# A change to a kernel

A Trainium2 kernel in raw Bass. Each change is traced through the code before it is run; then its result is given, and at the end why.

## The inputs

From the reference program:

~~~python
D_MODEL = 1024
BATCH = 1
SEQ = 512
DEPTH = 1
N_HEADS = 8
HEAD_DIM = D_MODEL // (2 * N_HEADS)
V_DIM = 2 * HEAD_DIM
ATT_QK_WIDTH = N_HEADS * 2 * HEAD_DIM
ATT_V_WIDTH = N_HEADS * V_DIM
ROPE_DIM = HEAD_DIM // 4
ROPE_THETA = 500000.0
Q_BLOCK = 128
POOL_WINDOWS = (2, 4, 8, 16)
N_POOL_GROUPS = 4
POOL_GROUP_IN = 128
POOL_WIDTH = N_POOL_GROUPS * POOL_GROUP_IN
POOL_GROUP_OUT = D_MODEL // N_POOL_GROUPS
N_BRANCHES = 2
D_FF = 4 * D_MODEL
IN_WIDTH = 2 * ATT_QK_WIDTH + ATT_V_WIDTH + POOL_WIDTH + N_BRANCHES * D_MODEL
RMS_EPS = 1e-6
SB_HEADS = 8
SB_HEAD_DIM = 64
SB_WIDTH = SB_HEADS * SB_HEAD_DIM
CONV_WIDTH = D_MODEL // 2
CONV_K = 3
MEM_LEN = 256
MEM_HEADS = 4
MEM_HEAD_DIM = D_MODEL // MEM_HEADS
FFN_HIDDEN = -(-8 * D_MODEL // (3 * 256)) * 256
EPS = 1e-6
IN_SPLITS = (SB_WIDTH, SB_WIDTH, SB_WIDTH, CONV_WIDTH, CONV_WIDTH, CONV_WIDTH, D_MODEL, D_MODEL)
IN_WIDTH_2 = sum(IN_SPLITS)
_drawn_inputs = setup_inputs
def setup_inputs(seed=0):
    out = dict(first_inputs(seed))
    for name, value in second_inputs(seed + 1).items():
        if name != "x":
            out[name + "_2"] = value
    return out
def setup_inputs(seed=0):
    import zlib
    import numpy as np
    out = dict(_drawn_inputs(seed))
    spreads = {}
    factors = {'lam_k1': 3.373,
     'lam_q2': 3.578,
     'subln_g': 5.017,
     'norm_mem_q_2': 8.0,
     'norm_mem_kv_2': 7.405,
     'norm_ffn_2': 8.0}
    for name, (base, spread) in spreads.items():
        noise = np.random.default_rng([zlib.crc32(name.encode()), seed]).standard_normal(out[name].shape)
        drawn = base * np.exp(spread * noise) if base else spread * noise
        out[name] = __import__('jax').numpy.asarray(drawn.astype(out[name].dtype))
    for name, factor in factors.items():
        out[name] = (out[name] * factor).astype(out[name].dtype)
    return out
~~~

## The kernel

This version passes the check below. Parts that the changes do not touch are left out, as marked.

~~~python
import math
from contextlib import ExitStack
import numpy as np
import concourse.bass as bass
from concourse import mybir
F32 = mybir.dt.float32
F32R = mybir.dt.float32r
I32 = mybir.dt.int32
ALU = mybir.AluOpType
ACT = mybir.ActivationFunctionType
AX = mybir.AxisListType.X
P = 128
S = 512
# ... lines 14 to 26 left out
MEM = 256
# ... lines 28 to 35 left out
NRAW, NW = 3, 3
# ... lines 37 to 44 left out
SPARE = -1
# ... lines 46 to 66 left out
DIRECT = 6
SLOTS, AHEAD = 10, 6
SUM_AT, ADDED, EARLY = (0, 1, 2, 5), 1, 7
PLACES = (0, 3, 1, 2, 0, 2, 0, 1)
# ... lines 71 to 78 stand in the diff
WIDTHS = (FIRST, S - FIRST)
ADDS = (("mlp", 7), ("c1", 7), ("c2", 7), *(("attn", k) for k in range(1, 8)))
ROWS = 2
def plan():
    u = [("va0", 0, 512), ("va", (0, 0), 512)]
    u += [("va", (h, kp), 1024) for h in range(2) for kp in range(4) if (h, kp) != (0, 0)]
    for kind, i in HEADS_A:
        u.append((kind, i, 256 if kind == "wp" else 1024))
    u += [("wo", n, 1024) for n in range(8)]
    def up(q):
# ... lines 89 to 91 left out
    def sevens(p0, p1):
        return [("su", (p, j), S) for p in range(p0, p1) for j in range(7)]
    u += up(0) + down(0) + sevens(MID_FIRST, 12) + down(1) + sevens(12, 16)
    u += [("dn", 8 * q + n, 1024) for n, q in LAST_DOWN]
    u += [("vb", (0, kp), 1024) for kp in range(4)]
    u += [(name, p, 1024) for name, p in PAIRS_B]
    for n in range(2):
# ... lines 99 to 105 stand in the diff
    u += [("qm", n, 1024) for n in range(8)]
    u += [("vm", (1, kp), 1024) for kp in range(4)]
# ... lines 108 to 124 left out
class Places:
# ... lines 126 to 128 left out
        wide, half, cycle, raw = 0, 0, (), 0
# ... lines 130 to 163 left out
    def seven_loads(self, v, p):
        side, key = p % 2, MID + p
        behind = self.pair_held[side]
        sums = ("sums", key, None, max(behind, self.plain_held[3]) if side == 0 else behind)
# ... lines 168 to 173 left out
class Order:
    def __init__(self):
        self.steps, self.units = [], plan()
        self.places = Places(self.units)
        self.unit_of, self.turn_of, self.freed_by = {}, {}, []
        self.clock, self.jobs = 0, {}
        self.taken, self.split, self.settled, self.loaded = 0, 0, 0, 0
        self.items = tail()
# ... lines 182 to 187 stand in the diff
        self.build()
    def put(self, *step):
        assert step[0] != "diff_hi" or step[1] == 0 or ("wp", step[1] - 1, 1) in self.emitted
        self.steps.append(step)
        self.emitted.add(step)
# ... lines 193 to 201 left out
        while step not in self.emitted and not any(step in steps for steps in self.chains):
# ... lines 203 to 207 left out
        assert step in self.emitted, step
    def later(self, n, *step, first=False):
        at = self.jobs.setdefault(self.clock + n, [])
        at.insert(0 if first else len(at), step)
    def tick(self):
        self.clock += 1
        for step in self.jobs.pop(self.clock - 1, ()):
            if step[0] == "chain":
                self.chains.append(step[1])
            else:
                self.put(*step)
        self.one_of_chains()
        if sum(len(steps) for steps in self.chains) > BACKLOG:
            self.one_of_chains()
# ... lines 222 to 226 left out
        for q, (name, n, part, _) in enumerate(self.items):
# ... lines 228 to 330 left out
    def item(self, name, n, part):
        q, first = self.item_of[name, n, part], self.item_of["st", DIRECT, 0]
# ... lines 333 to 338 left out
        for part in range(2):
            self.tick()
            self.put("item", self.item(name, n, part), g)
    def take(self, name, i, ahead=NW):
        u = self.taken
        assert self.units[u][:2] == (name, i), (self.units[u], name, i)
        self.split_to(u, ahead)
        self.taken += 1
        return u
    def bank(self, step):
        self.freed_by.append(step)
        self.turn_of[step] = len(self.freed_by) - 1
# ... lines 351 to 378 left out
    def v_gemm(self, name, half, n_tok, between, ahead=(NW,) * 4):
# ... lines 380 to 428 left out
        for n, tick in enumerate((0, 1, 3)):
# ... lines 430 to 466 left out
    def rotate(self, p):
# ... lines 468 to 473 left out
        else:
            kinds = ("rot_raw", "rot_shuf", "rot_sin", "rot_add", "rot_hi", "rot_lo", "rot_out")
            for n, kind in enumerate(kinds):
                self.later(2 + n, kind, p)
    def heads_a(self):
        done, gated = {}, {}
        for n, (kind, i) in enumerate(HEADS_A):
# ... lines 481 to 555 left out
    def up(self, f):
# ... lines 557 to 583 left out
        for kt in range(4):
# ... lines 585 to 601 left out
    def mlp(self):
# ... lines 603 to 612 left out
        self.down(1)
# ... lines 614 to 619 stand in the diff
            o = start + t * PACE_B - self.clock
# ... lines 621 to 626 left out
    def block_b(self):
# ... lines 628 to 655 left out
        def gates(n):
            for w in range(2):
                self.gemm(("sa", "sb")[w], n, ("gate_b", n, w))
                self.later(0, "gate_b", n, w)
        def branch(n, w):
            self.gemm(("ba", "bb")[w], n, ("branch", n, w))
            self.put("branch", n, w)
        for n in range(2):
# ... lines 664 to 684 stand in the diff
            self.put("sq", "mq", n)
# ... lines 686 to 707 left out
        step = ("residual", "om", 0)
# ... lines 709 to 714 left out
        step = ("residual", "om", 1)
        g1 = self.bank(step)
# ... lines 717 to 735 left out
        step = ("res_half", n, half)
# ... lines 737 to 745 left out
    def pair(self, f):
# ... lines 747 to 807 left out
    def tally(self, *kinds, each=1, but=()):
        n, at = 0, {}
        for step in self.steps:
            if step[0] in kinds and step not in but:
                n += each
                at[step] = n
        return at
    def before(self, *kinds):
        prev, at = None, {}
        for step in self.steps:
# ... lines 818 to 821 left out
def program(nc, a, out):
    order = Order()
# ... lines 824 to 831 stand in the diff
        def sb(name, shape, dt=F32):
# ... lines 833 to 841 left out
        T = sb("T", [P, 8, S])
        F = sb("F", [P, 3, S])
        RB = sb("RB", [P, S])
        XGh, XGl = sb("XGh", [P, 8, S], F32R), sb("XGl", [P, 8, S], F32R)
        MGh, MGl = sb("MGh", [P, 8, S], F32R), sb("MGl", [P, 8, S], F32R)
        Vh, Vl = sb("Vh", [P, 8, S], F32R), sb("Vl", [P, 8, S], F32R)
        QK = sb("QK", [P, 2, 8, S], F32R)
# ... lines 849 to 852 left out
        MSK = sb("MSK", [P, S])
# ... lines 854 to 856 left out
        G = pb("G", [P, 2, S])
        SC = pb("SC", [P, 2, S])
        TP = pb("TP", [P, 2, S])
        O = pb("O", [P, S])
        M = pb("M", [P, S])
        OM = (O, M)
# ... lines 863 to 878 left out
        QMh = QK[:, 0, 0:4, :].rearrange("p a (b m) -> p (a b) m", b=2)
        QMl = QK[:, 1, 0:4, :].rearrange("p a (b m) -> p (a b) m", b=2)
        Z = [T[:, 4, 0:MEM], T[:, 4, MEM:S], T[:, 5, 0:MEM], T[:, 5, MEM:S], T[:, 6, 0:MEM], T[:, 6, MEM:S]]
        SCm = SC[:, :, :].rearrange("p a (b m) -> p (a b) m", b=2)
# ... lines 883 to 889 stand in the diff
            return {6: COS, 7: X[:, 2, :]}.get(h, (X[:, 2, :], RB[:, :])[h % 2])
# ... lines 891 to 945 left out
        ONEF = ONE[:, :].bitcast(F32)
# ... lines 947 to 954 stand in the diff
        ONE_OUT, W_LESS = F[:, 2, 0:HALF_S], F[:, 2, HALF_S:S]
        T_SUM = (F[:, 0, :], F[:, 1, :])
        def raw_tile(third):
            return RAW[:, third, :] if third < NRAW else T[:, 4:6, :].rearrange("p a s -> p (a s)")
# ... lines 959 to 964 stand in the diff
            return (QK[:, 0, 7, :], QK[:, 1, 7, :]) if v is None else (Vh[:, v, :], Vl[:, v, :])
        STAT = {"attn": (F[:, 0, :], (F[:, 1, :], F[:, 2, :], T[:, 3, :], T[:, 4, :])), "mlp": (F[:, 0, :], (F[:, 1, :], F[:, 2, :])),
                "c1": (F[:, 0, :], (F[:, 1, :], T[:, 3, :])), "c2": (T[:, 0, :], (T[:, 1, :], T[:, 2, :])),
# ... lines 968 to 979 left out
        w_hi, w_lo, unit_done = sem("w_hi"), sem("w_lo"), sem("unit_done")
# ... lines 981 to 983 left out
        g_moved = sem("g_moved")
        MOVED = tally("gate", "pool_in", "conv_u", "gate_b")
# ... lines 986 to 997 left out
        sum_done, ms_done, r_exp, r_done = sem("sum_done"), sem("ms_done"), sem("r_exp"), sem("r_done")
        NRM = tally("norm", "norm2", "norm2b", "norm_half")
        SUM, n = {}, 0
        for step in steps:
# ... lines 1002 to 1038 left out
        o_sq, ss_done, ss_ln, rs_done, op_done, eps_set = (sem(n) for n in (
# ... lines 1040 to 1046 left out
        for step in steps:
# ... lines 1048 to 1060 left out
        sb_done, sb_masked, sb_fail, sb_win = sem("sb_done"), sem("sb_masked"), sem("sb_fail"), sem("sb_win")
# ... lines 1062 to 1064 left out
        tb_done, wtb_hi, wtb_lo = sem("tb_done"), sem("wtb_hi"), sem("wtb_lo")
        TB = tally("turn_b", each=2)
        pvb_done, ob_hi, ob_lo = sem("pvb_done"), sem("ob_hi"), sem("ob_lo")
        PVB = tally("pv_b", each=2)
        mb_sum, mb_hi, mb_lo = sem("mb_sum"), sem("mb_hi"), sem("mb_lo")
        MB = tally("merge_b")
# ... lines 1071 to 1085 left out
        SUMMED = tally("tile_sum")
        X_LOAD = 32
# ... lines 1088 to 1094 stand in the diff
        for i, (name, _, third, _) in enumerate(fetches):
            if name not in ("sums", "b22"):
                n[third] += 1
                RAW_LOADS[name, fetches[i][1]] = n[third]
        def taken(name, n, part=1):
            return item_of[name, n, part] + 1
        def seven_done(f, j):
            return (unit_done, unit("su", (f - MID, j))) if f >= MID else (i_done, taken("st", f, j))
        def rounded(f, j):
            if f >= MID:
# ... lines 1105 to 1110 stand in the diff
        fh_done, fh_sq, fh_acc, out_done = sem("fh_done"), sem("fh_sq"), sem("fh_acc"), sem("out_done")
        HALF, ACCH = tally("sq_half"), tally("sq_half", but=[("sq_half", 7, 0), ("sq_half", 7, 1)])
        OUT = tally("out")
# ... lines 1114 to 1118 left out
        def unit(name, i):
            return unit_at[name, i] + 1
# ... lines 1121 to 1124 left out
        def _(e):
            cst = a["cst"]
            for step in steps:
# ... lines 1128 to 1132 left out
                elif kind == "load" and places.loads[arg[0]][0] != "unit":
                    name, f, third, behind = places.loads[arg[0]]
                    gate_w, more = pair_source(f)
                    b = b_tiles(f)
                    if name == "sums" and f == MID + MID_FIRST:
# ... lines 1138 to 1143 stand in the diff
                    if name == "sums":
                        e.dma_start(b["t3"], more[:, 0:S]).then_inc(d_b12[f % 2], 16)
# ... lines 1146 to 1235 left out
                elif kind == "rot_out":
# ... lines 1237 to 1239 left out
                    for j in range(2 if p == 0 else 4):
                        sl = slot(2 * p + j // 2, j % 2)
                        e.dma_start(QK[ROT, :, sl, :].bitcast(F32), T[32 * j:32 * j + 32, 1:3, :]).then_inc(d_rout, 16)
                elif kind == "mask_b":
                    e.wait_ge(sa_max, 2 * SA["scores_a", 7, 0])
                    e.wait_ge(prep_dve, PREP_DVE["a_lo", 0, 3])
# ... lines 1246 to 1252 stand in the diff
                    e.wait_ge(out_done, OUT[step])
# ... lines 1254 to 1256 left out
        def _(e):
# ... lines 1258 to 1317 left out
            def chunks(u, g, k0, k1):
                name, i, width = units[u]
                dst = SC[:, 0, :] if g == SPARE else G[:, g % 2, 0:MEM] if name == "km" else G[:, g % 2, :]
# ... lines 1321 to 1329 left out
                for k in range(k0, k1):
# ... lines 1331 to 1333 left out
                    first = made(name, i, k)
# ... lines 1335 to 1344 left out
                    if last:
                        t.then_inc(unit_done, 1)
# ... lines 1347 to 1351 left out
            v_free = {("va", 1, 0): (lam_exp, 1), ("va", 1, 1): (ms_done, NRM["norm", "attn"]),
                      ("va", 1, 3): (col_done, COL["cols", "attn"]),
# ... lines 1354 to 1362 stand in the diff
                wth, wtl = weights
                for j in range(4):
# ... lines 1365 to 1367 left out
                    t = mm(bank[:, j * P:S], Vl[:, v, c], wth[:, j, j * P:S], stop=(j == 3))
                return t
            left_of = {j: (lambda kt, s=s: (SVh[s][:, kt, :], SVl[s][:, kt, :])) for j, s in ((0, 0), (1, 1), (3, 2), (5, 3))}
# ... lines 1371 to 1376 stand in the diff
                    e.wait_ge(ones_set, 1)
                    for _ in range(WARM):
                        e.matmul(SC[:, 0, 0:P], ONEF, ONEF, start=True, stop=True)
# ... lines 1380 to 1400 left out
                elif kind == "item":
# ... lines 1402 to 1407 left out
                    for kt in range(c // P):
                        k, at = 4 * part + kt, slice(kt * P, (kt + 1) * P)
                        hi, lo = moving(name, n, k)
                        first = made(name, n, k)
# ... lines 1412 to 1420 left out
                        t = mm(G[:, g % 2, :], wl[:, at], hi, stop=(last and part == 1))
                    t.then_inc(i_done, 1)
                elif kind == "seventh":
# ... lines 1424 to 1434 stand in the diff
                            e.wait_ge(om_lo, 8)
                        elif second:
                            e.wait_ge(ms_done, NRM["norm", "mlp" if mid else "ffn"])
                        else:
                            e.wait_ge(seven_dve, SEVEN_DVE["c12", pairs[n - 2]])
# ... lines 1440 to 1455 left out
                    elif j == 3:
                        if first and mid:
                            e.wait_ge(wt_lo, TURN["turn_a", 7, 3])
                        elif not first:
                            e.wait_ge(seven_dve, SEVEN_DVE["c21", pairs[n - 1]])
                    elif j == 4:
                        e.wait_ge(seven_act, SEVEN_ACT["one_out", pairs[n]])
                    elif j == 5:
                        e.wait_ge(seven_dve, SEVEN_DVE["v_less", pairs[n]])
                    else:
                        e.wait_ge(seven_dve, SEVEN_DVE["c22", pairs[n]])
# ... lines 1467 to 1474 stand in the diff
                        if kt == 0:
                            e.wait_ge(w_lo if mid else i_lo, q + 1)
                        t = mm(bank, wl[:, at], hi, stop=(kt == 3))
                    t.then_inc(unit_done if mid else i_done, 1)
# ... lines 1479 to 1682 left out
                elif kind == "pv_b":
                    p = arg[0]
                    for c, bank in enumerate((O, M)):
# ... lines 1686 to 1692 left out
                        e.wait_ge(wtb_lo, 8 * p + 7 + c)
                        pv_heads(bank, turned_of(c), lambda j: j, p).then_inc(pvb_done, 1)
                elif kind == "scores_m":
                    h = arg[0]
                    for m in range(4):
# ... lines 1698 to 1704 stand in the diff
                            c = 2 * h + kk
                            qs = slice(m * P, (m + 1) * P)
                            if m == 0:
                                e.wait_ge(km_hi, c + 1)
                                e.wait_ge(qm_hi, QM["qm", c])
# ... lines 1710 to 1752 left out
        def _(e):
            loaded = [None]
            def table(func):
                if loaded[0] not in TABLES[func]:
                    loaded[0] = TABLES[func][0]
                    e.preload_act_table_set(loaded[0])
            def hi(dst, src, scale=1.0):
                return e.activation(dst, src, ACT.Copy, scale=scale)
# ... lines 1761 to 1767 left out
            for step in steps:
# ... lines 1769 to 1772 left out
                elif kind in ("split", "plain_hi"):
# ... lines 1774 to 1776 left out
                    if places.free_after[v] >= 0:
                        e.wait_ge(unit_done, places.free_after[v] + 1)
                    hi(w_tile(v)[0], raw_tile(third)[:, 0:c]).then_inc(w_hi, 1)
                elif kind == "split_hi":
                    v = arg[0]
                    p, j = units[v][1]
                    f = MID + p
                    if places.free_after[v] >= 0:
# ... lines 1785 to 1790 stand in the diff
                        e.wait_ge(d_raw[f % 2], 16 * RAW_LOADS["pair", f])
                    elif j == 5:
                        e.wait_ge(d_b22[f % 2], X_LOAD + 16 * (TURN7[f] // 2 + 1))
                    hi(w_tile(v)[0], b_tiles(f)[SEVEN[j]]).then_inc(w_hi, 1)
                elif kind == "xsplit" and arg != (0, 0):
                    st, k = arg
# ... lines 1797 to 1800 left out
                    elif st == 2:
                        e.wait_ge(fin_a, FINA["final_a", k])
                        if k == 0:
                            e.wait_ge(unit_done, unit("su", (15, 6)))
# ... lines 1805 to 1811 stand in the diff
                    k = arg[0]
                    e.wait_ge(xn_mul, k + 1)
                    hi(XGh[:, k, :], X[:, k, :]).then_inc(xn_hi, 1)
# ... lines 1815 to 1820 left out
                elif kind == "sq":
# ... lines 1822 to 1826 left out
                    elif name == "c1":
                        e.wait_ge(g_empty, EMPTY["residual", "dn", 24 + k])
                    elif name == "c2":
# ... lines 1830 to 1835 stand in the diff
                        if name == "mlp":
                            e.wait_ge(pd_lo, 4)
                        elif name in ("c1", "c2"):
                            e.wait_ge(w_lo, unit("su", (15, 6)))
# ... lines 1840 to 1845 stand in the diff
                            e.wait_ge(r_done, NRM["norm", "ffn"])
                            table(ACT.Ln)
                    if k > len(sqs):
                        e.wait_ge(acc_done, ACC["sq", name, k - len(sqs)])
# ... lines 1850 to 2081 left out
                elif kind == "gate_b":
# ... lines 2083 to 2086 left out
                    elif n == 1:
                        e.wait_ge(cy_lo, 4)
# ... lines 2089 to 2104 stand in the diff
                    n = arg[0]
                    if n == 0:
                        e.wait_ge(unit_done, unit("mx", 7))
                    e.wait_ge(unit_done, gemm_done(step))
                    hi(QMh[:, n, :], G[:, turn_of[step] % 2, 0:MEM]).then_inc(km_hi, 1)
# ... lines 2110 to 2173 left out
                        e.wait_ge(LOADED[third], 16 * RAW_LOADS[name, n])
                    hi(item_tile(q)[0], src).then_inc(i_hi, 1)
# ... lines 2176 to 2185 stand in the diff
                elif kind == "one_out":
# ... lines 2187 to 2204 stand in the diff
                    e.activation(T[:, f % 2, HALF_S:S], T[:, f % 2, HALF_S:S], ACT.Silu).then_inc(seven_act, 1)
                elif kind == "fg":
# ... lines 2207 to 2209 left out
                    e.activation(T[:, f % 2, :], T[:, f % 2, :], ACT.Silu).then_inc(s_silu, 1)
# ... lines 2211 to 2281 left out
        def _(e):
            def lo(dst, src, hi, scale=None):
                if scale is None:
                    return e.tensor_tensor(dst, src, hi.bitcast(F32), ALU.subtract)
                return e.scalar_tensor_tensor(dst, src, scale, hi.bitcast(F32), ALU.mult, ALU.subtract)
# ... lines 2287 to 2296 left out
            for step in steps:
# ... lines 2298 to 2325 left out
                elif kind == "xsplit":
                    st, k = arg
# ... lines 2328 to 2481 left out
                elif kind == "win":
                    g, j = arg
                    w, src, dst = 2 ** j, (0, 1, 2, 1)[j], (1, 2, 1, 2)[j]
# ... lines 2485 to 2671 left out
                elif kind == "wt_b":
                    p, g = arg
                    for c in range(2):
                        h_, l_ = turned_of(c)
                        for i in GROUPS[g]:
# ... lines 2677 to 2679 left out
                            lo(l_[:, 0:i + 1, at], v, h_[:, 0:i + 1, at]).then_inc(wtb_lo, 1)
                elif kind == "out_b":
                    p = arg[0]
                    for c, bank in enumerate((O, M)):
                        r = slice(c * HEAD, (c + 1) * HEAD)
                        e.wait_ge(ob_hi, 2 * p + 1 + c)
# ... lines 2686 to 2698 stand in the diff
                    lo(L[:, k, :], u0, H[:, k, :]).then_inc(mb_lo, 1)
                elif kind == "mem_split":
                    k = arg[0]
                    y = Z[k % 2 + 4]
                    if k == 0:
                        e.wait_ge(r_done, NRM["norm", "mem"])
# ... lines 2705 to 2786 left out
                    lo(wl, src, wh).then_inc(i_lo, 1)
# ... lines 2788 to 2799 stand in the diff
                        if not first and f != first_pairs[section][1]:
# ... lines 2801 to 2805 left out
                        e.wait_ge(d_raw[f % 2], 16 * RAW_LOADS["pair", f])
# ... lines 2807 to 2814 left out
                    elif i == 2:
                        e.wait_ge(t_sum, SUMMED["tile_sum", f, 1])
                        e.tensor_tensor(b["t3"], b["t3"], b["b22"], ALU.add).then_inc(t_sum, 1)
                    else:
                        if added_at(f) is not None:
                            e.wait_ge(d_raw[f % 2], 16 * RAW_LOADS["pair", f])
                        e.wait_ge(t_sum, SUMMED["tile_sum", f, 3] - 1)
# ... lines 2822 to 2858 stand in the diff
                elif kind == "unit_lo":
# ... lines 2860 to 2869 left out
                elif kind == "w_less":
# ... lines 2871 to 2873 left out
                    e.wait_ge(seven_act, SEVEN_ACT["one_out", f])
                    e.wait_ge(*seven_done(f, 1))
                    e.tensor_tensor(W_LESS, TP[:, 0, 0:HALF_S], ONE_OUT, ALU.subtract).then_inc(seven_dve, 1)
                elif kind == "v_less":
                    n = TURN7[arg[0]]
                    e.wait_ge(seven_dve, SEVEN_DVE["w_less", pairs[n]])
                    e.tensor_tensor(ONE_OUT, W_LESS, OM[n % 2][:, 0:HALF_S], ALU.subtract).then_inc(seven_dve, 1)
# ... lines 2881 to 2905 stand in the diff
                    if f < DIRECT:
                        e.wait_ge(s_silu, f + 1)
                        e.wait_ge(g_empty, EMPTY["fu_out", f])
                    else:
                        e.wait_ge(seven_act, SEVEN_ACT["c11", f])
                        e.wait_ge(seven_act, SEVEN_ACT["silu", f])
                        e.wait_ge(seven_dve, SEVEN_DVE["c12", f])
# ... lines 2913 to 3009 left out
~~~

## The check

Each version is built for the chip and then run in the instruction-level simulator with its race detector on. The run must end, and the outputs must be finite and agree with the reference within bounds. A version can fail by a data race, a semaphore race, a deadlock, NaN or inf, wrong values, a read of memory that it has not written, or a refusal by the build. The simulator fills memory that was never written with NaN and refuses most reads of bytes that still belong to an earlier tile.

## Change 1, to the kernel above

~~~diff
--- before.py
+++ after.py
@@ -71,8 +71,9 @@
 HALF_S = S // 2
 LAST_DOWN = ((0, 2), (1, 2), (0, 3), (1, 3), *((n, q) for n in range(2, 8) for q in (2, 3)))
 MID, MID_FIRST, MID_PAIRS = 100, 4, 12
+GATED, GATE_FIRST = MID + 20, 4
 AHEAD_M = 6
-RAW_MLP = {("up", 0): (0, 1, 2, 0, 1, 2, 0, 1), ("dn", 0): (2, 0, 1, 2, 0, 2, 0, 1), ("dn", 8): PLACES, ("dn", 16): (0, 3, 0, 0, 2, 1, 0, 2),
+RAW_MLP = {("up", 0): (0, 1, 2, 0, 1, 2, 0, 1), ("dn", 0): (2, 0, 1, 2, 0, 2, 0, 1), ("dn", 8): PLACES, ("bb", GATE_FIRST): (0, 1, 0, 1), ("ba", GATE_FIRST): (0, 1, 0, 1), ("dn", 16): (0, 3, 0, 0, 2, 1, 0, 2),
            ("dn", 24): (1, 2, 2, 1, 0, 2, 1, 0)}
 FIRST = 288
 PARTS = (slice(0, FIRST), slice(FIRST, S))
@@ -99,7 +100,11 @@
         u += [("sa", n, 1024), ("sb", n, 1024), ("bb", n, 512)]
     u += [("ba", n, 512) for n in range(2)]
     for n in range(2, 8):
-        u += [("sa", n, 1024), ("sb", n, 1024), ("bb", n, 512), ("ba", n, 512)]
+        if n < GATE_FIRST:
+            u += [("sa", n, 1024), ("sb", n, 1024)]
+        else:
+            u += sevens(GATED - MID + n, GATED - MID + n + 1)
+        u += [("bb", n, 512), ("ba", n, 512)]
     u += [("mx", n, 1024) for n in range(8)]
     u += [("km", n, 1024) for n in range(8)]
     u += [("vm", (0, kp), 1024) for kp in range(4)]
@@ -182,6 +187,7 @@
         self.item_of = {(name, n, part): q for q, (name, n, part, _) in enumerate(self.items)}
         self.rounded, self.rest, self.fetched = 0, 0, 0
         self.fetches, self.pairs = self.tail_loads(), [f for f in range(22) if ("st", f, 0) in self.item_of]
+        self.gated = [GATED + n for n in range(GATE_FIRST, 8)]
         self.middle = [MID + p for p in range(MID_FIRST, MID_FIRST + MID_PAIRS)]
         self.chains, self.emitted = [], set()
         self.beside = None
@@ -614,6 +620,21 @@
         for p in range(12, 16):
             self.seven_up(p)
         self.down_both()
+    def prepare_gates(self, start):
+        for kt in range(4):
+            for n, kinds in enumerate((("h",), ("s13", "s2"), ("s4", "s_hi"), ("s_lo",))):
+                for kind in kinds:
+                    self.later(start + 3 * kt + n, kind, 2, kt)
+    def seven_gates(self, i):
+        f = GATED + i
+        for j in range(7):
+            self.tick()
+            if j == 0:
+                for n, kind in ((3, "one_out"), (3, "w_less"), (3, "v_less"), (4, "c22"), (5, "c11"), (6, "c12"), (6, "c21")):
+                    self.later(n, kind, f)
+                self.later(6, "sigmoid", f, 1)
+                self.later(7, "sigmoid", f, 0)
+            self.put("seventh", f, j, self.take("su", (f - MID, j)))
     def attention_b(self, start):
         for t in range(12):
             p, g = t // 3, t % 3
@@ -664,21 +685,26 @@
             gates(n)
             branch(n, 1)
         self.drain()
+        self.prepare_gates(0)
         for n in range(2):
             branch(n, 0)
             self.put("merge_b", n)
-        self.put("mem_load")
-        for k in range(8):
-            self.later(4 + k, "sq", "mem", k)
-            self.later(20 + k, "mem_split", k)
-        self.later(17, "norm", "mem")
         for n in range(2, 8):
-            gates(n)
+            if n < GATE_FIRST:
+                gates(n)
+            else:
+                self.seven_gates(n)
+            if n == GATE_FIRST + 1:
+                self.put("mem_load")
             branch(n, 1)
             branch(n, 0)
             self.put("merge_b", n)
         self.drain()
     def memory(self):
+        for k in range(8):
+            self.later(k // 3, "sq", "mem", k)
+            self.later(8 + k, "mem_split", k)
+        self.later(5, "norm", "mem")
         for n in range(8):
             self.residual("mx", n, n, ("residual", "mx", n))
             self.put("xsplit", 3, n)
@@ -824,8 +850,9 @@
     steps, units, unit_of, turn_of, freed_by = order.steps, order.units, order.unit_of, order.turn_of, order.freed_by
     tally, before = order.tally, order.before
     items, item_of, fetches, places = order.items, order.item_of, order.fetches, order.places
-    first_pairs = (order.middle[0:2], order.pairs[0:2])
-    pairs = order.middle + order.pairs
+    first_pairs = (order.middle[0:2], order.pairs[0:2], order.gated[0:2])
+    pairs = order.middle + order.gated + order.pairs
+    last_gated = order.gated[-1]
     unit_at = {u: n for n, u in enumerate((name, i) for name, i, _ in units)}
     ctx = ExitStack()
     with ctx:
@@ -883,7 +910,7 @@
         zbuf = [(MGh, MGl), (XGh, XGl)]
         fbuf = [(MGh, MGl), (XGh, XGl)]
         merged = [(QKh, QKl, k) for k in range(4)] + [(Vh, Vl, k) for k in range(4)]
-        sgb = [(F[:, 2, :], T[:, 7, :]), (F[:, 0, :], F[:, 1, :])]
+        sgb = [(F[:, 2, :], T[:, 7, :]), (F[:, 0, :], F[:, 1, :]), (F[:, 2, :], T[:, 7, :])] + 5 * [(RB[:, :], MSK[:, :])]
         def gate_of(h, w):
             if w == 1:
                 return X[:, 3, :]
@@ -947,8 +974,12 @@
         H = Vh[:, :, :].bitcast(F32)
         SVh, SVl = ([QK[:, w, 2 * j:2 * j + 2, :].rearrange("p a (b s) -> p (a b) s", b=2) for j in range(4)] for w in range(2))
         S_AT = 4 + 2 * (1 - DIRECT % 2)
-        SUMS = T[:, S_AT:S_AT + 2, :].rearrange("p a (b s) -> p (a b) s", b=2)
-        def halves_of(kt):
+        SUMS = [T[:, at:at + 2, :].rearrange("p a (b s) -> p (a b) s", b=2) for at in (S_AT, S_AT, 0)]
+        GATE_SUMS = tuple(t.rearrange("p (j a) (b s) -> p j (a b) s", a=2, b=2)
+                          for t in (QK[:, 0, 4:8, :], QK[:, 1, 4:8, :], Vh[:, 4:8, :], Vl[:, 4:8, :]))
+        def halves_of(section, kt):
+            if section == 2:
+                return T[:, 2, :], T[:, 3, :]
             return (F[:, 0, :], F[:, 1, :]) if kt % 2 == 0 else (F[:, 2, :], MSK[:, :])
         def sums_to(w, kt):
             return QK[:, w, :, :].rearrange("p (j a) (b s) -> p j (a b) s", a=2, b=2)[:, :, kt, :]
@@ -959,6 +990,8 @@
         def b_tiles(f):
             return {"t1": T[:, 4 + 2 * (f % 2), :], "t3": T[:, 5 + 2 * (f % 2), :], "b11": RAW[:, f % 2, 0:S],
                     "b21": RAW[:, f % 2, S:2 * S], "b22": RAW[:, 2, f % 2 * S:f % 2 * S + S], "t2": T_SUM[0], "t4": T_SUM[1]}
+        def made_in(f):
+            return (RB[:, :], MSK[:, :]) if f >= GATED else (T[:, f % 2, :], T[:, 2 + f % 2, :])
         SEVEN = ("t1", "t2", "b11", "t3", "b21", "b22", "t4")
         def sq_tiles(name):
             v = {"c1": 7, "c2": 6}.get(name)
@@ -1088,7 +1121,7 @@
         prep_act, prep_dve, seven_act, seven_dve, t_sum = (sem(n) for n in (
             "prep_act", "prep_dve", "seven_act", "seven_dve", "t_sum"))
         PREP_ACT, PREP_DVE = tally("s_hi", "a_hi"), tally("h", "s13", "s2", "s4", "s_lo", "a_lo")
-        SEVEN_ACT, SEVEN_DVE = tally("one_out", "c11", "silu"), tally("w_less", "v_less", "c22", "c12", "c21")
+        SEVEN_ACT, SEVEN_DVE = tally("one_out", "c11", "silu", "sigmoid"), tally("w_less", "v_less", "c22", "c12", "c21")
         TURN7 = {f: k for k, f in enumerate(pairs)}
         RAW_LOADS, n = dict((("pair", f), k) for f, k in places.pair_nth.items()), list(places.count)
         n[3] += LOADED_BEFORE[3]
@@ -1105,6 +1138,8 @@
                 return (w_hi, unit("su", (f - MID, j))), (w_lo, unit("su", (f - MID, j)))
             return (i_hi, taken("st", f, j)), (i_lo, taken("st", f, j))
         def pair_source(f):
+            if f >= GATED:
+                return a["sa"][f - GATED], a["sb"][f - GATED]
             return (a["up"][2 * (f - MID)], a["up"][2 * (f - MID) + 1]) if f >= MID else (a["fg"][f], a["fu"][f])
         def added_at(f):
             return f - DIRECT if DIRECT <= f < DIRECT + ADDED else None
@@ -1138,6 +1173,10 @@
                         e.wait_ge(r_done, NRM["norm", "mlp"])
                     elif name == "sums" and f == MID + MID_FIRST + 1:
                         e.wait_ge(prep_dve, PREP_DVE["s_lo", 0, 3])
+                    elif name == "sums" and f == GATED + GATE_FIRST:
+                        e.wait_ge(tb_done, TB["turn_b", 3, 2])
+                    elif name == "sums" and f == GATED + GATE_FIRST + 1:
+                        e.wait_ge(mb_lo, MB["merge_b", 2])
                     if behind:
                         e.wait_ge(w_hi, behind)
                         e.wait_ge(w_lo, behind)
@@ -1246,7 +1285,7 @@
                     for c in range(2):
                         e.dma_start(MSK[:, c * P:(c + 1) * P], cst[:, K_MB:K_MB + P]).then_inc(d_mask, 16)
                 elif kind == "mem_load":
-                    e.wait_ge(tb_done, TB["turn_b", 3, 2])
+                    e.wait_ge(prep_dve, PREP_DVE["s_lo", 2, 3])
                     e.dma_start(T[:, 0:4, :], a["mem"]).then_inc(d_mem, 16)
                 elif kind == "out":
                     packed, result = outputs(*arg)
@@ -1354,9 +1393,10 @@
                       ("vb", 0, 0): (seven_act, SEVEN_ACT["c11", MID + 14]), ("vb", 0, 1): (seven_act, SEVEN_ACT["c11", MID + 15]),
                       ("vb", 0, 2): (seven_dve, SEVEN_DVE["w_less", MID + 15]),
                       ("vb", 0, 3): (seven_dve, SEVEN_DVE["c21", MID + 15]),
-                      ("vm", 0, 0): (wtb_lo, 2 * 16 - 1), ("vm", 0, 1): (wtb_lo, 2 * 16),
+                      ("vm", 0, 0): (seven_dve, SEVEN_DVE["w_less", last_gated]),
+                      ("vm", 0, 1): (seven_dve, SEVEN_DVE["c21", last_gated]),
                       ("vm", 1, 0): (om_lo, 3), ("vm", 1, 1): (om_lo, 4)}
-            m_free = {"mlp": (ss_ln, 8), "mem": (ob_lo, PVB["pv_b", 3]), "mq": (ms_done, NRM["norm", "mem"]),
+            m_free = {"mlp": (ss_ln, 8), "mem": (seven_dve, SEVEN_DVE["c12", last_gated]), "mq": (ms_done, NRM["norm", "mem"]),
                       "ffn": (om_lo, 8)}
             def pv_heads(bank, weights, v_of, vcol):
                 c = slice(vcol * P, (vcol + 1) * P)
@@ -1371,6 +1411,13 @@
             left_of[2] = lambda kt: (Vh[:, kt, 0:HALF_S], Vl[:, kt, 0:HALF_S])
             left_of[4] = lambda kt: (Vh[:, 4 + kt, 0:HALF_S], Vl[:, 4 + kt, 0:HALF_S])
             left_of[6] = lambda kt: (Vh[:, 4 + kt, HALF_S:S], Vl[:, 4 + kt, HALF_S:S])
+            def left_of_gates(j, kt):
+                if j in (0, 1, 3, 5):
+                    s = (0, 1, 3, 5).index(j)
+                    h, l = GATE_SUMS[2 * (s // 2):2 * (s // 2) + 2]
+                    return h[:, s % 2, kt, :], l[:, s % 2, kt, :]
+                k, half = kt if j == 2 else 4 + kt, slice(HALF_S, S) if j == 6 else slice(0, HALF_S)
+                return XGh[:, k, half], XGl[:, k, half]
             for step in steps:
                 kind, arg = step[0], step[1:]
                 if kind == "ones":
@@ -1424,11 +1471,18 @@
                     f, j, q = arg
                     n = TURN7[f]
                     mid = f >= MID
-                    first, second = (f == pair for pair in first_pairs[0 if mid else 1])
+                    gated = f >= GATED
+                    first, second = (f == pair for pair in first_pairs[2 if gated else 0 if mid else 1])
                     wh, wl = w_tile(q) if mid else item_tile(q)
                     bank = (OM[n % 2], TP[:, 0, :], SC[:, n % 2, :], TP[:, 1, :], SC[:, n % 2, :], OM[n % 2], TP[:, 1, :])[j]
                     bank = bank[:, 0:HALF_S]
-                    if j == 0:
+                    if gated and (j == 0 and (first or second)):
+                        e.wait_ge(ob_lo, PVB["pv_b", 3])
+                    elif gated and first and j in (1, 3):
+                        e.wait_ge(wtb_lo, 2 * 16)
+                    elif gated and (j == 2 and (first or second)):
+                        e.wait_ge(sb_win, 12)
+                    elif j == 0:
                         if first and mid:
                             e.wait_ge(op_done, 8)
                         elif first:
@@ -1467,8 +1521,10 @@
                     e.wait_ge(w_hi if mid else i_hi, q + 1)
                     for kt in range(4):
                         at = slice(kt * P, (kt + 1) * P)
-                        hi, lo = left_of[j](kt)
-                        if first and j in (0, 2):
+                        hi, lo = left_of_gates(j, kt) if gated else left_of[j](kt)
+                        if gated and first and j == 0:
+                            e.wait_ge(prep_dve, PREP_DVE["s_lo", 2, kt])
+                        elif first and j in (0, 2) and not gated:
                             e.wait_ge(prep_dve, PREP_DVE["s_lo" if j == 0 else "a_lo", 0 if mid else 1, kt])
                         mm(bank, wh[:, at], hi, start=(kt == 0 and j < 4))
                         mm(bank, wh[:, at], lo)
@@ -1698,7 +1754,7 @@
                         dst = SC[:, m // 2, (m % 2) * MEM:(m % 2 + 1) * MEM]
                         if m % 2 == 0:
                             if h == 0:
-                                e.wait_ge(sb_win, 12)
+                                e.wait_ge(seven_act, SEVEN_ACT["c11", last_gated])
                             else:
                                 e.wait_ge(sm_exp, 4 * h - 2 + m)
                         for kk in range(2):
@@ -1785,6 +1841,8 @@
                         e.wait_ge(unit_done, places.free_after[v] + 1)
                     else:
                         e.wait_ge(pv_done, PV["pv_a", 7])
+                    if f == GATED + GATE_FIRST:
+                        e.wait_ge(pvb_done, PVB["pv_b", 3])
                     if j in (0, 1, 3, 6):
                         e.wait_ge(t_sum, SUMMED["tile_sum", f, (0, 1, 3, 6).index(j)])
                     elif j == 2:
@@ -1805,7 +1863,7 @@
                     else:
                         e.wait_ge(g_empty, EMPTY["residual", {1: "wo", 3: "mx", 4: "om"}[st], k])
                         if k == 0:
-                            e.wait_ge(unit_done, {1: unit("g1", 7), 3: unit("sb", 7), 4: unit("qm", 7)}[st])
+                            e.wait_ge(unit_done, {1: unit("g1", 7), 3: unit("su", (last_gated - MID, 6)), 4: unit("qm", 7)}[st])
                     dst = {0: MGh, 2: QKh}.get(st, XGh)
                     hi(dst[:, k, :], X[:, k, :], gain(GAINS[st], k)).then_inc(x_hi, 1)
                 elif kind == "x_mul":
@@ -1830,6 +1888,8 @@
                         e.wait_ge(fin_a, FINA["final_a", k])
                     elif name == "mem":
                         e.wait_ge(d_mem, 16)
+                        if k == 0:
+                            e.wait_ge(w_lo, unit("su", (last_gated - MID, 6)))
                     else:
                         e.wait_ge(g_empty, EMPTY["residual", x_of[name], k])
                     if k == 0:
@@ -1840,6 +1900,8 @@
                             e.wait_ge(z_lo, len(UP))
                         elif name == "mq":
                             e.wait_ge(mb_lo, MB["merge_b", 7])
+                            e.wait_ge(w_lo, unit("su", (last_gated - MID, 6)))
+                            e.wait_ge(seven_dve, SEVEN_DVE["c21", last_gated])
                         elif name == "ffn":
                             e.wait_ge(r_done, NRM["norm", "mq"])
                         elif name == "fin":
@@ -2089,16 +2151,18 @@
                     elif n >= 2 and w == 0:
                         e.wait_ge(mb_lo, MB["merge_b", n - 2])
                     e.wait_ge(unit_done, gemm_done(step))
-                    e.activation(sgb[n % 2][w], G[:, turn_of[step] % 2, :], ACT.Sigmoid).then_inc(g_moved, 1)
+                    e.activation(sgb[n][w], G[:, turn_of[step] % 2, :], ACT.Sigmoid).then_inc(g_moved, 1)
                 elif kind == "merge_b":
                     n = arg[0]
                     H, _, k = merged[n]
                     if n == 0:
                         e.wait_ge(pvb_done, PVB["pv_b", 3])
                     e.wait_ge(mb_sum, MB[step])
-                    hi(H[:, k, :], sgb[n % 2][0]).then_inc(mb_hi, 1)
+                    hi(H[:, k, :], sgb[n][0]).then_inc(mb_hi, 1)
                 elif kind == "mem_split":
                     k = arg[0]
+                    if k == 0:
+                        e.wait_ge(unit_done, unit("su", (last_gated - MID, 6)))
                     e.wait_ge(mem_y, k + 1)
                     hi(WTmh[:, k, :], Z[k % 2 + 4]).then_inc(mem_hi, 1)
                 elif kind == "km":
@@ -2176,10 +2240,16 @@
                 elif kind == "s_hi":
                     section, kt = arg
                     e.wait_ge(prep_dve, PREP_DVE["s4", section, kt])
-                    hi(sums_to(0, kt), SUMS).then_inc(prep_act, 1)
+                    if section == 2:
+                        if kt == 0:
+                            e.wait_ge(pvb_done, PVB["pv_b", 3])
+                        hi(GATE_SUMS[0][:, :, kt, :], SUMS[2][:, 0:2, :])
+                        hi(GATE_SUMS[2][:, :, kt, :], SUMS[2][:, 2:4, :]).then_inc(prep_act, 1)
+                    else:
+                        hi(sums_to(0, kt), SUMS[section]).then_inc(prep_act, 1)
                 elif kind == "a_hi":
                     section, kt = arg
-                    h0, h1 = halves_of(kt)
+                    h0, h1 = halves_of(section, kt)
                     e.wait_ge(prep_dve, PREP_DVE["h", section, kt])
                     hi(Vh[:, kt, 0:HALF_S], h0[:, 0:HALF_S])
                     hi(Vh[:, 4 + kt, :], h1).then_inc(prep_act, 1)
@@ -2187,18 +2257,29 @@
                     n = TURN7[arg[0]]
                     if n > 0:
                         e.wait_ge(seven_dve, SEVEN_DVE["c22", pairs[n - 1]])
+                    if arg[0] == GATED + GATE_FIRST:
+                        e.wait_ge(mb_lo, MB["merge_b", 2])
                     e.wait_ge(*seven_done(arg[0], 2))
                     hi(ONE_OUT, SC[:, n % 2, 0:HALF_S]).then_inc(seven_act, 1)
                 elif kind == "c11":
                     f = arg[0]
-                    if f >= MID:
+                    if f >= GATED:
+                        table(ACT.Sigmoid)
+                        e.wait_ge(mb_lo, MB["merge_b", f - GATED - 1])
+                    elif f >= MID:
                         e.wait_ge(z_lo, UP[2 * (f - MID) - 4] if f >= MID + MID_FIRST + 2 else UP[7])
                     else:
                         table(ACT.Silu)
                         e.wait_ge(u_done, FU[f - 2])
                     e.wait_ge(*seven_done(f, 4))
-                    e.activation(T[:, f % 2, 0:HALF_S], SC[:, TURN7[f] % 2, 0:HALF_S], ACT.Relu if f >= MID else ACT.Silu).then_inc(
-                        seven_act, 1)
+                    e.activation(made_in(f)[0][:, 0:HALF_S], SC[:, TURN7[f] % 2, 0:HALF_S],
+                                 ACT.Sigmoid if f >= GATED else ACT.Relu if f >= MID else ACT.Silu).then_inc(seven_act, 1)
+                elif kind == "sigmoid":
+                    f, w = arg
+                    table(ACT.Sigmoid)
+                    e.wait_ge(seven_dve, SEVEN_DVE["c12" if w else "c21", f])
+                    part = made_in(f)[1] if w else made_in(f)[0][:, HALF_S:S]
+                    e.activation(part, part, ACT.Sigmoid).then_inc(seven_act, 1)
                 elif kind == "silu":
                     f = arg[0]
                     e.wait_ge(seven_dve, SEVEN_DVE["c21", f])
@@ -2686,13 +2767,16 @@
                         lo(MGl[r, p, :], bank[r, :], MGh[r, p, :]).then_inc(ob_lo, 1)
                 elif kind == "branch":
                     n, w = arg
-                    dst = sgb[n % 2][w]
+                    dst = sgb[n][w]
                     e.wait_ge(unit_done, gemm_done(step))
-                    e.wait_ge(g_moved, MOVED["gate_b", n, w])
+                    if n < GATE_FIRST:
+                        e.wait_ge(g_moved, MOVED["gate_b", n, w])
+                    else:
+                        e.wait_ge(seven_act, SEVEN_ACT["sigmoid", GATED + n, w])
                     e.tensor_tensor(dst, dst, G[:, turn_of[step] % 2, :], ALU.mult).then_inc(g_empty, 1)
                 elif kind == "merge_b":
                     n = arg[0]
-                    (u0, u1), (H, L, k) = sgb[n % 2], merged[n]
+                    (u0, u1), (H, L, k) = sgb[n], merged[n]
                     e.wait_ge(g_empty, max(EMPTY["branch", n, 0], EMPTY["branch", n, 1]))
                     e.tensor_tensor(u0, u0, u1, ALU.add).then_inc(mb_sum, 1)
                     e.wait_ge(mb_hi, MB[step])
@@ -2788,12 +2872,14 @@
                 elif kind == "tile_sum":
                     f, i = arg
                     b, n = b_tiles(f), TURN7[f]
-                    first = f in (first_pairs[0][0], first_pairs[1][0])
-                    section = 0 if f >= MID else 1
+                    first = f in [pair[0] for pair in first_pairs]
+                    section = 2 if f >= GATED else 0 if f >= MID else 1
                     if not first and i in (1, 3):
                         hi_made, lo_made = rounded(pairs[n - 1], (1, 6)[i // 2])
                         e.wait_ge(*hi_made)
                         e.wait_ge(*lo_made)
+                    elif i == 1 and section == 2:
+                        e.wait_ge(mb_lo, MB["merge_b", 1])
                     elif i == 1:
                         e.wait_ge(prep_dve, PREP_DVE["a_lo", section, 2])
                     if i == 0:
@@ -2822,37 +2908,50 @@
                         e.tensor_tensor(b["t4"], b["t2"], b["b21"], ALU.add).then_inc(t_sum, 1)
                 elif kind == "h":
                     section, kt = arg
+                    if section == 2:
+                        if kt == 0:
+                            e.wait_ge(tb_done, TB["turn_b", 3, 2])
+                        else:
+                            e.wait_ge(prep_dve, PREP_DVE["s4", 2, kt - 1])
+                        for at, k in zip(halves_of(section, kt), (kt, 4 + kt)):
+                            t = e.tensor_tensor(at, XGh[:, k, :].bitcast(F32), XGl[:, k, :].bitcast(F32), ALU.add)
+                        t.then_inc(prep_dve, 1)
+                        continue
                     if kt == 0:
                         e.wait_ge(r_done, NRM["norm", ("mlp", "ffn")[section]])
                     elif kt >= 2:
                         e.wait_ge(prep_dve, PREP_DVE["a_lo", section, kt - 2])
-                    for at, k in zip(halves_of(kt), (kt, 4 + kt)):
+                    for at, k in zip(halves_of(section, kt), (kt, 4 + kt)):
                         t = e.scalar_tensor_tensor(at, X[:, k, :], gain((G_MLP, G_FFN)[section], k), RB[:, :], ALU.mult, ALU.mult)
                     t.then_inc(prep_dve, 1)
                 elif kind == "s13":
                     section, kt = arg
-                    h0, h1 = halves_of(kt)
+                    h0, h1 = halves_of(section, kt)
                     e.wait_ge(prep_dve, PREP_DVE["h", section, kt])
                     if kt > 0:
                         e.wait_ge(prep_dve, PREP_DVE["s_lo", section, kt - 1])
-                    e.tensor_tensor(SUMS[:, 0, :], h1[:, HALF_S:S], h0[:, HALF_S:S], ALU.subtract)
-                    e.tensor_tensor(SUMS[:, 2, :], h0[:, 0:HALF_S], h0[:, HALF_S:S], ALU.subtract).then_inc(prep_dve, 1)
+                    e.tensor_tensor(SUMS[section][:, 0, :], h1[:, HALF_S:S], h0[:, HALF_S:S], ALU.subtract)
+                    e.tensor_tensor(SUMS[section][:, 2, :], h0[:, 0:HALF_S], h0[:, HALF_S:S], ALU.subtract).then_inc(prep_dve, 1)
                 elif kind == "s2":
                     section, kt = arg
                     e.wait_ge(prep_dve, PREP_DVE["s13", section, kt])
-                    e.tensor_tensor(SUMS[:, 1, :], SUMS[:, 0, :], halves_of(kt)[0][:, 0:HALF_S], ALU.add).then_inc(prep_dve, 1)
+                    e.tensor_tensor(SUMS[section][:, 1, :], SUMS[section][:, 0, :], halves_of(section, kt)[0][:, 0:HALF_S], ALU.add).then_inc(prep_dve, 1)
                 elif kind == "s4":
                     section, kt = arg
                     e.wait_ge(prep_dve, PREP_DVE["s2", section, kt])
-                    e.tensor_tensor(SUMS[:, 3, :], SUMS[:, 1, :], halves_of(kt)[1][:, 0:HALF_S],
+                    e.tensor_tensor(SUMS[section][:, 3, :], SUMS[section][:, 1, :], halves_of(section, kt)[1][:, 0:HALF_S],
                                     ALU.subtract).then_inc(prep_dve, 1)
                 elif kind == "s_lo":
                     section, kt = arg
                     e.wait_ge(prep_act, PREP_ACT["s_hi", section, kt])
-                    lo(sums_to(1, kt), SUMS, sums_to(0, kt)).then_inc(prep_dve, 1)
+                    if section == 2:
+                        lo(GATE_SUMS[1][:, :, kt, :], SUMS[2][:, 0:2, :], GATE_SUMS[0][:, :, kt, :])
+                        lo(GATE_SUMS[3][:, :, kt, :], SUMS[2][:, 2:4, :], GATE_SUMS[2][:, :, kt, :]).then_inc(prep_dve, 1)
+                    else:
+                        lo(sums_to(1, kt), SUMS[section], sums_to(0, kt)).then_inc(prep_dve, 1)
                 elif kind == "a_lo":
                     section, kt = arg
-                    h0, h1 = halves_of(kt)
+                    h0, h1 = halves_of(section, kt)
                     e.wait_ge(prep_act, PREP_ACT["a_hi", section, kt])
                     lo(Vl[:, kt, 0:HALF_S], h0[:, 0:HALF_S], Vh[:, kt, 0:HALF_S])
                     lo(Vl[:, 4 + kt, :], h1, Vh[:, 4 + kt, :]).then_inc(prep_dve, 1)
@@ -2881,25 +2980,30 @@
                 elif kind == "c22":
                     f = arg[0]
                     e.wait_ge(seven_dve, SEVEN_DVE["v_less", f])
-                    if f >= MID:
+                    if f >= GATED:
+                        e.wait_ge(mb_lo, MB["merge_b", f - GATED - 1])
+                    elif f >= MID:
                         e.wait_ge(z_hi, UP[2 * (f - MID) - 3] if f >= MID + MID_FIRST + 2 else UP[7])
                     else:
                         e.wait_ge(ff_hi, FU[f - 2])
                         e.wait_ge(ff_lo, FU[f - 2])
                     e.wait_ge(*seven_done(f, 3))
-                    e.tensor_tensor(T[:, 2 + f % 2, HALF_S:S], ONE_OUT, TP[:, 1, 0:HALF_S], ALU.subtract).then_inc(seven_dve, 1)
+                    e.tensor_tensor(made_in(f)[1][:, HALF_S:S], ONE_OUT, TP[:, 1, 0:HALF_S], ALU.subtract).then_inc(seven_dve, 1)
                 elif kind == "c12":
                     f = arg[0]
                     e.wait_ge(*seven_done(f, 5))
-                    e.tensor_tensor(T[:, 2 + f % 2, 0:HALF_S], W_LESS, OM[TURN7[f] % 2][:, 0:HALF_S], ALU.subtract).then_inc(seven_dve, 1)
+                    e.tensor_tensor(made_in(f)[1][:, 0:HALF_S], W_LESS, OM[TURN7[f] % 2][:, 0:HALF_S],
+                                    ALU.subtract).then_inc(seven_dve, 1)
                 elif kind == "c21":
                     f = arg[0]
-                    if f >= MID:
+                    if f >= GATED:
+                        e.wait_ge(mb_lo, MB["merge_b", f - GATED - 1])
+                    elif f >= MID:
                         e.wait_ge(z_lo, UP[2 * (f - MID) - 4] if f >= MID + MID_FIRST + 2 else UP[7])
                     else:
                         e.wait_ge(u_done, FU[f - 2])
                     e.wait_ge(*seven_done(f, 6))
-                    e.tensor_tensor(T[:, f % 2, HALF_S:S], TP[:, 1, 0:HALF_S], W_LESS, ALU.subtract).then_inc(seven_dve, 1)
+                    e.tensor_tensor(made_in(f)[0][:, HALF_S:S], TP[:, 1, 0:HALF_S], W_LESS, ALU.subtract).then_inc(seven_dve, 1)
                 elif kind == "z_mul":
                     f = arg[0]
                     s_, u_ = T[:, f % 2, :], T[:, 2 + f % 2, :]
~~~

### Trace

1. The hunks in order.
- Constants: GATED=120, GATE_FIRST=4; RAW thirds for `bb`/`ba` 4..7.
- Plan: `sa`/`sb` 4..7 become `sevens(24..27)`.
- Order: `gated`=[124..127], `prepare_gates`, `seven_gates`. `mem_load` moves to n=5, and the mem statistics move to `memory`.
- Program: `pairs` gains 4 entries, `sgb` grows to 8. SUMS becomes a list of three entries, with GATE_SUMS (QK 4:8, Vh/Vl 4:8), `halves_of` section 2 (T2,T3) and `made_in` (RB,MSK).
- Sync: load waits and the mem_load wait.
- PE: `vm` and `m_free` waits, `left_of_gates`, seventh waits on O/M/TP/SC, scores_m.
- ACT: waits on split_hi, xsplit, sq, mem_split, one_out and c11; new `sigmoid`; s_hi section 2.
- DVE: branch, merge_b, tile_sum, prep, c22/c12/c21.

2. Are the gated indices consistent? Middle is 112-4+4..., that is MID+4..MID+15 = 104..115, 12 entries, so TURN7 of 124..127 is 12..15. Parity of f and n agrees, and the final pairs shift by 4, keeping parity. `X_LOAD + 16 * (TURN7[f] // 2 + 1)` grows by 32 per side, matching two more loads per side.

3. Does the prep write the right operands? `h` adds XGh+XGl rows kt and 4+kt into T2,T3. SUMS[2] is T0:T1 as four 256-wide rows. GATE_SUMS[0] is QK[:,0,4:8] seen as [P,2,4,256]; `[:, :, kt, :]` is [P,2,256], matching `SUMS[2][:,0:2]`. Reading back, s=2 gives `GATE_SUMS[2:4]`, j 0, so row 2, as written by `SUMS[2][:, 2:4]`. j=2, 4, 6 read XG rows kt lower, 4+kt lower and 4+kt upper, the same roles as `left_of`. The operands match.

4. Is the prep ordered? `h` kt=0 waits turn_b 3,2, the wait mem_load formerly used for T0:T3. For kt=1, `h` waits s4 of kt 0, the last reader of T2,T3. s13 waits s_lo kt-1, which waited s_hi, so both readers of SUMS are past. s_hi kt=0 waits pv_b 3 before overwriting QK 4:8 and Vh 4:8. `merged` uses indices 0..3 of those tiles, so there is no overlap with 4:8 as far as the names show. PE j=0 waits `PREP_DVE["s_lo", 2, kt]` for each kt; later j follow. Closed.

5. Do tile slots collide with sgb? sgb[0], sgb[2] are F2,T7; sgb[1] is F0,F1; sgb[3..7] are RB,MSK. Pair 124 uses T4,T5; pair 125 uses T6,T7 after `MB["merge_b", 2]`. ONE_OUT (F2) waits merge_b 2, and w_less follows one_out. c11 of 124 waits merge_b 3 before writing RB, c22 likewise for MSK. For 127 they wait merge_b 6. Each gate buffer is freed before reuse.

6. Could those waits deadlock? tile_sum for 124 sits on DVE and waits merge_b 1, also on DVE. Eight units (sa,sb,bb,ba for 2 and 3) lie between `ba` 1 and su(24,0), and `take` splits ahead NW=3 by default, so merge_b 1 is emitted first. The loads follow unit order, and merge_b 2 needs only units up to ba 2, loaded earlier. No cycle shows.

7. Is the step order sound inside `seven_gates`? With j=0 at clock c, six more ticks pop c..c+5. So one_out, w_less, v_less (3), c22 (4), c11 (5) precede j=6. Jobs at c+6 (c12, c21, sigmoid 1) pop at the first tick after, and sigmoid 0 at the second. These fall in the `bb` and `ba` gemms, provided each gemm ticks at least once before its branch; the gemm body is left out. Then DVE holds c12, c21, branch 1, branch 0, and ACT holds c11, sigmoid 1, sigmoid 0. Branch 1 waits sigmoid 1, which waits c12: no circle. Branch 0 waits sigmoid 0, after c11 and c21.

8. PSUM banks. Pair n=12 uses O (0,5), TP0 (1), SC0 (2,4), TP1 (3,6); n=13 uses M and SC1. j=0 of both waits `ob_lo` for pv_b 3; j=1,3 of the first wait `wtb_lo` 32 = 4·8, the full count; j=2 of both waits `sb_win` 12. For n=14 and 15, j=0 waits c12 of pairs[n-2]. The j=1 and j=2 waits for later pairs are left out. Afterwards vm 0 waits w_less (TP0) and c21 (TP1), scores_m waits c11 (SC), and mem waits c12 of 127 (M, 15%2=1). The Trainium skill states that two engines in one bank and quadrant collide, so these releases matter; each names its last reader.

9. mem_load at n=5 writes T0:T3. It waits s_lo 2,3; SUMS and halves have no later reader, since gated results go to RB/MSK. Closed.

10. The mem statistics now run beside `mx`. Could mem's tiles meet the mq ones or F2? Formerly mem ran beside gates 2..6, when F0..F2 and T7 were live in sgb, so its scratch cannot be there. Z shows T4..T6 as its space. sq mem k=0 waits w_lo of the last su, freeing T4..T7; mq additionally waits c21, the last reader of F2. The STAT line for mem is left out.

11. Is RB safe when norm mq follows merge_b 7, whose last DVE read is `lo(L[:, k, :], u0, ...)`? The norm needs the accumulations behind `acc_done`, and the first `sq` of mq waits `MB["merge_b", 7]`. The norm body is left out, so this rests on no contradictory printed line. mem_split ends at job 15, beside eight mx residuals; `WTmh` waits the last su.

12. References to removed units: xsplit 3 used `unit("sb", 7)` and now waits su (27,6), the last reader of XGh. branch reads MOVED only for n<4. `unit("su", (15, 6))` still exists. c11 and sigmoid call `table(ACT.Sigmoid)`; the TABLES entry is left out.

13. Same-engine pairs: ACT s_hi and DVE s_lo each issue two writes, the second incrementing, to disjoint tiles; the wait is for the later one on an in-order queue (the Trainium skill calls ACT and DVE strict FIFO).

14. No fault follows from the printed lines. The riskiest new access is c11 of 124..127 writing RB, which the previous gate's merge still reads; `e.wait_ge(mb_lo, MB["merge_b", f - GATED - 1])` closes it. The remaining risk is a race in left-out waits around RB and the mem norm. The forecast is a pass.

Verdict before the run: it passes the check (chance of passing: 77 in 100).

### Result

The version passed the check. It also gave the right result on a Trainium2 chip.

## Why change 1 passed

A near version deadlocked:

~~~text
DeadlockException: Deadlock detected!
simulate(): machine quiescent with 13 timeline(s) still parked — deadlock:
  Core 0: DVE waits for ACT, ACT waits for DVE.
  Core 0: DVE is stuck at I-17628 (TensorTensor, kernel.py:2776): seven_act (Sem248) is 27 and must be >= 28. ACT I-13728 (Activation, kernel.py:2282) would add 1, but comes 1 instruction after I-13726, where ACT is stuck; 60 more instructions would add to it.
  Core 0: ACT is stuck at I-13726 (Activation, kernel.py:1816): mb_sum (Sem216) is 4 and must be >= 5. DVE I-17630 (TensorTensor, kernel.py:2781) would add 1, but comes 1 instruction after I-17628, where DVE is stuck; 3 more instructions would add to it.
[cut]
~~~

From that version to this one:

~~~diff
--- before.py
+++ after.py
@@ -631,8 +631,8 @@
             self.tick()
             if j == 0:
-                for n, kind in ((3, "one_out"), (3, "w_less"), (3, "v_less"), (4, "c22"), (5, "c11"), (6, "c12"), (7, "c21")):
+                for n, kind in ((3, "one_out"), (3, "w_less"), (3, "v_less"), (4, "c22"), (5, "c11"), (6, "c12"), (6, "c21")):
                     self.later(n, kind, f)
-                self.later(7, "sigmoid", f, 1)
-                self.later(8, "sigmoid", f, 0)
+                self.later(6, "sigmoid", f, 1)
+                self.later(7, "sigmoid", f, 0)
             self.put("seventh", f, j, self.take("su", (f - MID, j)))
     def attention_b(self, start):
~~~

The easiest place to break was the order of the ACT queue around each gated merge. `self.put("merge_b", n)` follows `branch(n, 0)` directly. On ACT that step is `e.wait_ge(mb_sum, MB[step])`, met only by the DVE sum after branch 0. Branch 0 waits `SEVEN_ACT["sigmoid", GATED + n, w]`. So sigmoid 0 must be put before `merge_b`, since the Trainium skill makes ScalarE's and VectorE's queues strict FIFO.

After j=0, six ticks of `seven_gates` release offsets 0 to 5. Offset 6 comes at the first tick after the pair, offset 7 at the second, offset 8 at the third. `self.later(7, "sigmoid", f, 0)` therefore needs two ticks before `merge_b`; the passing run agrees, while the gemm body is left out.

The near version put sigmoid 0 at 8. Its message shows the circle for n=4: `mb_sum` is 4 and must be 5, the fifth merge. `seven_act` is 27 and must be 28: 12 middle pairs give 24, then one_out, c11 and sigmoid 1 of 124 give 27, and sigmoid 0 is the 28th. DVE stands at the branch product, ACT at the merge's copy, with the needed Activation behind it. Sigmoid 1 at 7 did run, since it stood ahead of the merge on ACT.

The trace in hindsight. Step 7 came nearest: it computed that offsets 6 and 7 pop at the first and second tick after the pair, and made the forecast depend on a tick in each gemm. It left `merge_b` out of its ACT list, so the circle through `mb_sum` that the near version met was not named; step 14 chose the RB reuse instead, which no shown run breaks. Steps 7, 8, 10, 11 and 12 rested on left-out lines: the gemm ticks, later j=1 and j=2 waits, the STAT entry of mem, the norm body and TABLES. The pass settles these for the simulator, and the chip's right result was reported separately.

To carry over. When steps are delayed by ticks, as `sigmoid` is here, list each strict-FIFO engine's queue in emitted order, including the next consumer on the same engine (`merge_b` on ACT), and check that no step waits, through the other engine, for one put behind it.
